# Score and causal-mask matmuls of the prompt attention: order, column split and accumulation flags

A Trainium2 kernel in raw Bass, reviewed for correctness before it was run.

## The reference

~~~python
import jax, jax.numpy as jnp
from jax import lax
import numpy as np
D_MODEL = 1024
BATCH = 1
SEQ = 1024
DEPTH = 1
DEC_BATCH = 8
DEC_SEQ = 1
PAST_LEN = 4096
PAGE_SIZE = 128
N_HEADS = 8
HEAD_DIM = 64
ATT_DIM = N_HEADS * HEAD_DIM
CONV_DIM = D_MODEL - ATT_DIM
CONV_GROUPS = 8
CONV_WIDTH = 3
Q_BLOCK = 128
EPS = 1e-6
SB_BIAS_INIT = -8.0
PROJ_WIDTHS = (CONV_DIM, CONV_DIM, CONV_DIM, CONV_DIM, ATT_DIM, ATT_DIM, ATT_DIM, ATT_DIM)
PROJ_DIM = 4 * CONV_DIM + 4 * ATT_DIM
kernel_name = "hymba_shortconv_stickbreaking_decode_step"
def _rmsnorm(x, g):
    xf = x.astype(jnp.float32)
    y = xf * lax.rsqrt(jnp.mean(xf * xf, axis=-1, keepdims=True) + EPS)
    return (y * g.astype(jnp.float32)).astype(x.dtype)
def _split_points():
    pts, acc = [], 0
    for w in PROJ_WIDTHS[:-1]:
        acc += w
        pts.append(acc)
    return pts
def _stick_breaking(q, k, v, b_sb, q_pos, k_pos):
    z = jnp.einsum('bqhd,bkhd->bhqk', q, k).astype(jnp.float32) * (HEAD_DIM ** -0.5)
    z = z + b_sb.astype(jnp.float32)[None, :, None, None]
    mask = k_pos[None, :] < q_pos[:, None]
    log_keep = jnp.where(mask, jax.nn.log_sigmoid(-z), 0.0)
    after = lax.cumsum(log_keep, axis=3, reverse=True) - log_keep
    a = jnp.where(mask, jnp.exp(jax.nn.log_sigmoid(z) + after), 0.0)
    return jnp.einsum('bhqk,bkhd->bqhd', a.astype(v.dtype), v)
def _prompt_attend(q, k, v, b_sb):
    B, S, H, Dh = q.shape
    nb = S // Q_BLOCK
    qb = q.reshape(B, nb, Q_BLOCK, H, Dh).transpose(1, 0, 2, 3, 4)
    k_pos = jnp.arange(S, dtype=jnp.int32)
    def block(args):
        q_blk, i = args
        q_pos = i * Q_BLOCK + jnp.arange(Q_BLOCK, dtype=jnp.int32)
        return _stick_breaking(q_blk, k, v, b_sb, q_pos, k_pos)
    o = lax.map(block, (qb, jnp.arange(nb, dtype=jnp.int32)))
    return o.transpose(1, 0, 2, 3, 4).reshape(B, S, H, Dh)
def _sample_attend(q, k, v, b_sb, pool_k, pool_v, page_table):
    Bd, L, H, Dh = q.shape
    past = page_table.shape[1] * pool_k.shape[1]
    past_k = pool_k[page_table].reshape(Bd, past, H, Dh)
    past_v = pool_v[page_table].reshape(Bd, past, H, Dh)
    kk = jnp.concatenate([past_k, k], axis=1)
    vv = jnp.concatenate([past_v, v], axis=1)
    q_pos = past + jnp.arange(L, dtype=jnp.int32)
    k_pos = jnp.arange(past + L, dtype=jnp.int32)
    return _stick_breaking(q, kk, vv, b_sb, q_pos, k_pos)
def _mixer_layer(x, c, conv_prev, attend, w_ada, b_ada, g_pre, w_in, conv_w,
                 g_conv, b_sb, g_attn, w_out, g_post):
    Bsz, L, _ = x.shape
    shift, scale, gate = jnp.split(jax.nn.silu(c) @ w_ada + b_ada, 3, axis=-1)
    h = _rmsnorm(x, g_pre) * (1 + scale[:, None]) + shift[:, None]
    p = h @ w_in
    hc, bc, cc, gc, q, k, v, ga = jnp.split(p, _split_points(), axis=-1)
    u = cc * hc
    u_pad = jnp.concatenate([conv_prev.astype(u.dtype), u], axis=1)
    conv_y = sum(conv_w[i] * u_pad[:, i:i + L] for i in range(CONV_WIDTH))
    new_conv = u_pad[:, L:]
    ya = _rmsnorm(bc * conv_y, g_conv) * jax.nn.silu(gc)
    q = q.reshape(Bsz, L, N_HEADS, HEAD_DIM)
    k = k.reshape(Bsz, L, N_HEADS, HEAD_DIM)
    v = v.reshape(Bsz, L, N_HEADS, HEAD_DIM)
    o = attend(q, k, v, b_sb).reshape(Bsz, L, ATT_DIM)
    yb = _rmsnorm(o, g_attn) * jax.nn.silu(ga)
    m = jnp.concatenate([ya, yb], axis=-1) @ w_out
    y = x + gate[:, None] * _rmsnorm(m, g_post)
    return y, k, v, new_conv
def setup_inputs(seed: int = 0) -> dict:
    key = jax.random.key(seed)
    ks = jax.random.split(key, 20)
    n_pages = PAST_LEN // PAGE_SIZE
    n_used = DEC_BATCH * n_pages
    n_pool = n_used + max(1, n_used // 4)
    f32 = jnp.float32
    D = D_MODEL
    page_table = jax.random.permutation(ks[0], n_pool)[:n_used].reshape(DEC_BATCH, n_pages).astype(jnp.int32)
    return {
        "x_prompt": jax.random.normal(ks[1], (BATCH, SEQ, D), f32),
        "x_sample": jax.random.normal(ks[2], (DEC_BATCH, DEC_SEQ, D), f32),
        "c_prompt": jax.random.normal(ks[3], (BATCH, D), f32),
        "c_sample": jax.random.normal(ks[4], (DEC_BATCH, D), f32),
        "cache_k": jax.random.normal(ks[5], (DEPTH, n_pool, PAGE_SIZE, N_HEADS, HEAD_DIM), f32),
        "cache_v": jax.random.normal(ks[6], (DEPTH, n_pool, PAGE_SIZE, N_HEADS, HEAD_DIM), f32),
        "state_conv": jax.random.normal(ks[7], (DEPTH, DEC_BATCH, CONV_WIDTH - 1, CONV_DIM), f32),
        "page_table": page_table,
        "w_ada": jax.random.normal(ks[8], (DEPTH, D, 3 * D), f32) * (0.5 * D ** -0.5),
        "b_ada": jax.random.normal(ks[9], (DEPTH, 3 * D), f32) * 0.02,
        "g_pre": 1.0 + 0.01 * jax.random.normal(ks[10], (DEPTH, D), f32),
        "w_in": jax.random.normal(ks[11], (DEPTH, D, PROJ_DIM), f32) * D ** -0.5,
        "conv_w": jax.random.normal(ks[12], (DEPTH, CONV_WIDTH, CONV_DIM), f32) * CONV_WIDTH ** -0.5,
        "g_conv": 1.0 + 0.01 * jax.random.normal(ks[13], (DEPTH, CONV_DIM), f32),
        "b_sb": SB_BIAS_INIT + 0.1 * jax.random.normal(ks[17], (DEPTH, N_HEADS), f32),
        "g_attn": 1.0 + 0.01 * jax.random.normal(ks[14], (DEPTH, ATT_DIM), f32),
        "w_out": jax.random.normal(ks[15], (DEPTH, CONV_DIM + ATT_DIM, D), f32) * (CONV_DIM + ATT_DIM) ** -0.5,
        "g_post": 1.0 + 0.01 * jax.random.normal(ks[16], (DEPTH, D), f32),
    }
def reference(x_prompt, x_sample, c_prompt, c_sample, cache_k, cache_v, state_conv,
              page_table, w_ada, b_ada, g_pre, w_in, conv_w, g_conv, b_sb, g_attn, w_out, g_post):
    xp, xs = x_prompt, x_sample
    kp_l, vp_l, cp_l, ks_l, vs_l, cs_l = [], [], [], [], [], []
    for l in range(DEPTH):
        weights = (w_ada[l], b_ada[l], g_pre[l], w_in[l], conv_w[l], g_conv[l],
                   b_sb[l], g_attn[l], w_out[l], g_post[l])
        conv0 = jnp.zeros((xp.shape[0], CONV_WIDTH - 1, CONV_DIM), xp.dtype)
        xp, kp, vp, cp = _mixer_layer(xp, c_prompt, conv0, _prompt_attend, *weights)
        pool_k, pool_v = cache_k[l], cache_v[l]
        attend_s = lambda q, k, v, b, pk=pool_k, pv=pool_v: _sample_attend(q, k, v, b, pk, pv, page_table)
        xs, ksn, vsn, csn = _mixer_layer(xs, c_sample, state_conv[l], attend_s, *weights)
        kp_l.append(kp); vp_l.append(vp); cp_l.append(cp)
        ks_l.append(ksn); vs_l.append(vsn); cs_l.append(csn)
    return (xp, xs, jnp.stack(kp_l), jnp.stack(vp_l), jnp.stack(cp_l),
            jnp.stack(ks_l), jnp.stack(vs_l), jnp.stack(cs_l))
_drawn_inputs = setup_inputs
def setup_inputs(seed=0):
    import zlib
    import numpy as np
    out = dict(_drawn_inputs(seed))
    spreads = {}
    factors = {'g_pre': 4.568, 'g_conv': 8.0, 'b_sb': 7.991, 'g_attn': 8.0, 'g_post': 8.0}
    for name, (base, spread) in spreads.items():
        noise = np.random.default_rng([zlib.crc32(name.encode()), seed]).standard_normal(out[name].shape)
        drawn = base * np.exp(spread * noise) if base else spread * noise
        out[name] = __import__('jax').numpy.asarray(drawn.astype(out[name].dtype))
    for name, factor in factors.items():
        out[name] = (out[name] * factor).astype(out[name].dtype)
    return out
~~~

## The kernel before

This version passed the check below.

Parts that the change does not touch are left out, as marked.

~~~python
from contextlib import ExitStack
import concourse.bass as bass
from concourse import mybir
F32 = mybir.dt.float32
BF16 = mybir.dt.bfloat16
F32R = mybir.dt.float32r
I32 = mybir.dt.int32
ALU = mybir.AluOpType
ACT = mybir.ActivationFunctionType
AX_X = mybir.AxisListType.X
P = 128
D = 1024
KT = D // P
SEQ = 1024
TT = SEQ // P
NB = 8
NT = SEQ + NB
NTP = SEQ + 32
CH = NT // 3
HALF = 512
GROUPS = HALF // P
HD = 64
NH = 8
QC = 512
PAGES = 32
NPAIR = PAGES // 2
NQUAD = PAGES // 4
EPS = 1e-6
CLAMP = 40.0
HIDE = -2.0 ** 100
ADA_AT = (6, 14)
OUT_UNITS = 2 * TT
WO_ORDER = [0, 4, 1, 5, 2, 6, 3, 7]
LAST_QUADS = (1, 2, 4, 6, 8, 9)
LAST_PV = 10
SAMPLE_AT = OUT_UNITS - 3
POOL_CONSTS = 9
SLOTS = 32
ACT_SET = "natural_log_exp_and_others"
Q_, K_, V_, GC_, GA_, HC_, CC_, BC_ = range(8)
PART = [4, 5, 6, 3, 7, 0, 2, 1]
PJ = 24
MS = 7
M_QB0, M_KN0, M_KN1, M_KNS, M_QB1, M_CUM0, M_CUM1 = range(MS)
PARTS = [(t, 0, t + 1) for t in range(4)]
for t in range(4, TT):
    PARTS += [(t, t - 3, 4), (t, 0, t - 3)]
UNITS = [(t, b0, nb, h) for t, b0, nb in PARTS for h in range(2)]
NU = len(UNITS)
CARRIED = [u for u, (t, b0, nb, h) in enumerate(UNITS) if t >= 4 and b0 == 0]
CARRIES = [u for u, (t, b0, nb, h) in enumerate(UNITS) if b0 > 0]
R_BA, R_GP, R_CW, R_GC, R_GA, NPAR = 0, 16, 24, 36, 40, 44
LINKS = 8
KS = ((range(0, 1), range(1, 2)), (range(2, 6), range(6, 8)))
# ... lines 55 to 61 left out
def stick_breaking_mixer(nc, x_prompt, x_sample, c_prompt, c_sample, cache_k, cache_v, state_conv,
# ... lines 63 to 66 left out
    with ctx:
        ctx.enter_context(nc.allow_non_contiguous_dma(reason="per-channel rows of 512 bytes"))
        def sb(name, shape, dt=F32):
            return ctx.enter_context(nc.sbuf_tensor(name, shape, dt))
        def sem(name):
            return ctx.enter_context(nc.semaphore(name))
# ... lines 73 to 75 left out
        wsl = sb("wsl", [P, 2, KT, P])
        qT = sb("qT", [P, SEQ])
        kT = sb("kT", [P, NT])
        vN = sb("vN", [P, TT, P])
        gcb = sb("gcb", [P, NT])
# ... lines 81 to 113 left out
        nones = sb("nones", [P, P], F32R)
        unseen = sb("unseen", [P, P], BF16)
        ident_b = sb("ident_b", [P, P], BF16)
        ones = sb("ones", [P, P])
        par = sb("par", [P, NPAR])
# ... lines 119 to 135 left out
        ps = ctx.enter_context(nc.psum_tensor("ps", [P, 8, HALF], F32))
        Z, OB, PJB, DB, MB = 0, 3, 4, 6, 7
# ... lines 138 to 157 left out
        qsel_ready = sem("qsel_ready")
        z_full = sem("z_full"); zc_ready = sem("zc_ready"); exp_done = sem("exp_done")
        ln_done = sem("ln_done"); rise_ready = sem("rise_ready")
        scan_done = sem("scan_done"); carry_ready = sem("carry_ready"); lw_ready = sem("lw_ready")
# ... lines 162 to 192 left out
        def wo(k):
            early = {WO_ORDER[0]: qT[:, :], WO_ORDER[1]: sp[:, :, :].rearrange("p h c -> p (h c)"),
                     WO_ORDER[2]: wsl[:, 0, :, :].rearrange("p k c -> p (k c)")}
            return early.get(k, hT[:, k, 0:D])
# ... lines 197 to 208 left out
        N_SMALL = 9
        def run_groups(eng, body, last_differs=False):
            body(0, True, False)
            if last_differs:
                with eng.Fori(1, GROUPS - 1) as g:
                    body(g, False, False)
                body(GROUPS - 1, False, True)
            else:
                with eng.Fori(1, GROUPS) as g:
                    body(g, False, False)
        block = ctx.enter_context(nc.Block())
        @block.sync
        def _(sp_e):
# ... lines 222 to 225 left out
            ADA_FREE = {2: 1, 3: 2, 4: 3, 5: 4, 7: 5}
# ... lines 227 to 273 left out
            def load_v(seq, rr, used):
                numbers = pair_numbers(seq, 2 * rr)
                if used is not None:
                    sp_e.wait_ge(v_used, used)
                load_pair(vring[:, rr % 4], cache_v, numbers, v_full[rr % 4])
            def load_quad(g, first, t):
                parity, quad = quad_of(t)
                if quad is not None and not (first and parity == 1):
                    for rr in (2 * quad, 2 * quad + 1):
                        load_v(2 * g - parity, rr, None if first and quad < 2 else 16 * g - 8 * parity + quad - 1)
            def body(g, first, last):
                for t in range(SLOTS):
                    numbers = pair_numbers(2 * g + t // 16, 2 * (t % 16))
                    if not (first and t < 4):
                        sp_e.wait_ge(prod_ready, 32 * g + t - 3)
                    load_pair(kring[:, t % 4], cache_k, numbers, k_full[t % 4])
# ... lines 290 to 305 left out
            def last_values(rrs):
                for rr in rrs:
                    load_v(NB - 1, rr, NQUAD * (NB - 1) + rr // 2 - 1)
            sp_e.wait_ge(z_full, NU * GROUPS)
            load_wo(WO_ORDER[0])
            sp_e.wait_ge(scan_done, NU * GROUPS)
# ... lines 312 to 358 left out
        def _(pool):
            pool.memset(ident[:, :], 0.0).then_inc(pool_const, 1)
            pool.memset(tri, -1.0).then_inc(pool_const, 1)
            pool.memset(half[:, :], -0.5).then_inc(pool_const, 1)
            pool.memset(unseen[:, :], HIDE).then_inc(pool_const, 1)
            pool.memset(ident_b[:, :], 0.0).then_inc(pool_const, 1)
            pool.wait_ge(pool_const, 5)
            pool.affine_select(out=ident[:, :], in_=ident[:, :], compare_op=ALU.not_equal, fill=1.0, base=0,
                               pattern=[[-1, P]], channel_multiplier=1).then_inc(pool_const, 1)
            pool.affine_select(out=tri, in_=tri, compare_op=ALU.is_ge, fill=0.0, base=0,
                               pattern=[[-1, P]], channel_multiplier=1).then_inc(pool_const, 1)
            pool.affine_select(out=unseen[:, :], in_=unseen[:, :], compare_op=ALU.is_ge, fill=0.0, base=0,
                               pattern=[[-1, P]], channel_multiplier=1).then_inc(pool_const, 1)
            pool.affine_select(out=ident_b[:, :], in_=ident_b[:, :], compare_op=ALU.not_equal, fill=1.0, base=0,
                               pattern=[[-1, P]], channel_multiplier=1).then_inc(pool_const, 1)
            pool.wait_ge(var_ready, 2)
            pool.tensor_tensor(rs[:, 0:TT], ss[:, 0:TT], half[:, 0:TT], ALU.pow).then_inc(rstd_ready, 1)
            pool.tensor_tensor(rs[0:NB, TT:TT + 1], ss[0:NB, TT:TT + 1], half[0:NB, 0:1], ALU.pow).then_inc(rstd_ready, 1)
            def decode_scores(g, k, first):
                pool.wait_ge(red_done, 32 * g + 16 * (k + 1))
                if not (first and k == 0):
                    pool.wait_ge(d_a, 2 * g + k)
                pool.tensor_tensor(zb[:, :].rearrange("p (h r) -> p h r", h=NH), zd[:, k],
# ... lines 382 to 394 left out
            def body(g, first, last):
                for t in range(SLOTS):
                    if t % 16 == 0:
                        pool.wait_ge(ms_free, MS * g + (M_QB1 if t else M_QB0) + 1)
                    pool.wait_ge(k_full[t % 4], 32 * (8 * g + t // 4 + 1))
                    if not (first and t < 2):
                        pool.wait_ge(red_done, 32 * g + t - 1)
                    pool.tensor_tensor(
# ... lines 403 to 429 left out
        def _(act):
# ... lines 431 to 468 left out
            def evac(g, first, last, m):
                act.wait_ge(pj_full, PJ * g + m + 1)
                if m % 3 == 2 and 2 <= m <= 17:
                    load_w(g, m // 3 + 2)
                if m in (20, 23) and not last:
                    load_w(g + 1, m // 3 - 6)
                src = ps[:, PJB + m % 2, :]
                if m < 3:
                    n = CH if m < 2 else SEQ - 2 * CH
                    cols = slice(CH * m, CH * m + n)
                    run(qT[:, cols], src[:, 0:n], ACT.Copy, pj_free, scale=HD ** -0.5)
                elif m < 6:
                    run(kT[:, CH * (m - 3):CH * (m - 2)], src[:, 0:CH], ACT.Copy, pj_free)
                elif m < 8:
                    if m == 6 and not first:
                        act.wait_ge(vout, 16 * g)
                    run(vN[:, 4 * (m - 6):4 * (m - 5), :], src.rearrange("p (t c) -> p t c", t=4), ACT.Copy, pj_free)
                elif m == 8:
                    run(vS[:, bass.ds(g * P, P)], src[0:NB, 0:P], ACT.Copy, pj_free)
                else:
                    s, c = (m - 9) // 3, (m - 9) % 3
                    buf, off = ((gcb, 0), (gab, 0), (hcb, 0), (ub, 2), (bcb, 0))[s]
                    if m == 9 and not first:
                        act.wait_ge(group_done, g)
                    run(buf[:, off + CH * c:off + CH * (c + 1)], src[:, 0:CH], ACT.Copy, pj_free)
# ... lines 494 to 514 left out
            def decode_a(g, k, first):
                act.wait_ge(ms_free, MS * g + (M_CUM1 if k else M_CUM0) + 1)
                if not (first and k == 0):
                    act.wait_ge(v_used, 16 * g + NQUAD * k)
                run(apad[:, :, :], zb[:, :].rearrange("p (h r) -> p h r", h=NH), ACT.Exp, d_a)
            def weights(g, u, first):
                act.wait_ge(lwT_full, NU * g + u + 1)
                if not (first and u < 4):
                    act.wait_ge(pv_done, NU * g + u - 3)
                run(av[:, u % 4, 0:P * UNITS[u][2]], ps[:, Z + u % 3, 0:P * UNITS[u][2]], ACT.Exp, a_ready)
            def body(g, first, last):
                act.preload_act_table_set(ACT_SET)
                for t in range(SLOTS + 1):
                    u = t - 8
                    if 0 <= u < NU:
                        lo, head = first_col(u), UNITS[u][3]
                        act.wait_ge(zc_ready, NU * g + u + 1)
                        if not (first and u < 2):
                            act.wait_ge(lw_ready, NU * g + u - 1)
                        run(rise[:, u % 2, lo:QC], ps[:, Z + u % 3, 0:QC - lo], ACT.Relu, rise_ready,
# ... lines 535 to 567 left out
                run(gab[:, 0:SEQ], hcb[:, 0:SEQ], ACT.Square, sq_done)
            run_groups(act, body, last_differs=True)
            act.wait_ge(ss_rstd, 1)
            for n in range(OUT_UNITS):
# ... lines 572 to 595 left out
        def _(v):
# ... lines 597 to 658 left out
            PRO = links[0]
# ... lines 660 to 684 left out
            def body(g, first, last):
# ... lines 686 to 714 left out
                for t in range(SLOTS):
# ... lines 716 to 736 left out
                    if t == 13:
                        seq_q_copy(g, 1)
                    if t == 16 and not first:
                        own_heads(1)
                    if t == 17:
                        if not first:
                            own_heads_copy(1)
                        decode_clamp(0)
# ... lines 745 to 787 left out
            def clamp(g, u, first):
                lo, h = first_col(u), UNITS[u][3]
                v.wait_ge(z_full, NU * g + u + 1)
                if not (first and u < 3):
                    v.wait_ge(lwT_full, NU * g + u - 2)
                v.tensor_scalar(zc[:, u % 3, lo:QC], ps[:, Z + u % 3, 0:QC - lo],
# ... lines 794 to 831 left out
                v.wait_ge(d_oT, NB)
                v.tensor_copy(osT[:, :, NB - 1:NB], ps[:, DB, 0:GROUPS].unsqueeze(2)).then_inc(d_free, 1)
                v.wait_ge(d_free, NB)
                blk = lambda k: tmp[:, 32 * k:32 * k + 32].rearrange("p (g b) -> p g b", g=GROUPS)
                chan = lambda row: par[:, row:row + GROUPS].unsqueeze(2).to_broadcast([P, GROUPS, NB])
                lk(v.tensor_tensor(blk(2), stT[:, :, :, 0], chan(R_CW), ALU.mult))
                lk(v.tensor_tensor(blk(4), stT[:, :, :, 1], chan(R_CW + 4), ALU.mult))
                lk(v.tensor_tensor(blk(2), blk(2), blk(4), ALU.add))
                lk(v.tensor_tensor(blk(4), samp[:, 0], chan(R_CW + 8), ALU.mult))
                lk(v.tensor_tensor(blk(2), blk(2), blk(4), ALU.add))
                lk(v.tensor_tensor(blk(2), blk(2), samp[:, 1], ALU.mult))
                v.tensor_copy(blk(3), osT[:, :, :]).then_inc(e_w, 1)
                v.wait_ge(e_w, 1)
                lk(v.tensor_tensor(blk(4), blk(2), chan(R_GC), ALU.mult))
                lk(v.tensor_tensor(blk(5), blk(3), chan(R_GA), ALU.mult))
                v.tensor_tensor(blk(6), blk(4), samp[:, 2], ALU.mult).then_inc(e_ysT, 1)
                v.tensor_tensor(blk(7), blk(5), samp[:, 3], ALU.mult).then_inc(e_ysT, 1)
                v.wait_ge(conv_ps, 1)
                lk(v.tensor_copy(om[0:NB, :], ps[0:NB, DB, :]))
                v.tensor_copy(qb[0:2, 0, :], ps[0:2, MB, :]).then_inc(conv_sb, 1)
            def decode_mean():
                v.wait_ge(ss_ps, 2)
                v.tensor_scalar(ss[0:NB, 16:18], ps[0:NB, MB, 16:18], 1.0 / HALF, EPS, ALU.mult, ALU.add)\
                    .then_inc(ss_var, 1)
            def sample_mix():
                v.wait_ge(ss_rstd, 2)
                v.wait_ge(s_rows, 4)
                lk(v.tensor_scalar(sA, sA, rs[0:NB, 16:17], None, ALU.mult))
                v.scalar_tensor_tensor(sA, sB, rs[0:NB, 17:18], sA, ALU.mult, ALU.add).then_inc(s_mix, 1)
            def sample_var():
                v.wait_ge(s_sq, 1)
                v.tensor_scalar(ss[0:NB, 22:23], ss[0:NB, 28:29], EPS, None, ALU.add).then_inc(s_var, 1)
            def sample_out():
                v.wait_ge(s_rstd, 1)
                lk(v.scalar_tensor_tensor(sA, sA, rs[0:NB, 22:23], gps, ALU.mult, ALU.mult))
                v.wait_ge(xr_full[TT % 4], 16 * (TT // 4 + 1))
                v.tensor_tensor(sA, sA, kring[0:NB, TT % 4].rearrange("p j c -> p (j c)"), ALU.add).then_inc(ys_ready, 1)
            v.wait_ge(ss_rstd, 1)
            for n in range(OUT_UNITS):
                t, j = divmod(n, 2)
                if n == LAST_PV:
                    last_sequence()
                if n == LAST_PV + 1:
                    decode_rows()
                if n == LAST_PV + 3:
                    decode_mean()
                if n == SAMPLE_AT + 1:
                    sample_mix()
                v.wait_ge(ma_ready, n + 1)
                if t >= 2 and j == 0:
                    v.wait_ge(msq, 2 * t - 2)
                half_cols = slice(HALF * j, HALF * (j + 1))
                v.scalar_tensor_tensor(mm_(t)[:, half_cols], ps[:, 2 * (n % 3) + 1, :], rs[:, 8 + t:9 + t],
                                       ma(t)[:, half_cols], ALU.mult, ALU.add).then_inc(m_ready, 1)
                if n == SAMPLE_AT + 1:
                    sample_var()
                    sample_out()
                if j == 0:
                    continue
                v.wait_ge(msq, 2 * t + 2)
                sq = 24 + 2 * (t % 2)
                v.scalar_tensor_tensor(ss[:, 20 + t % 2:21 + t % 2], ss[:, sq:sq + 1], EPS, ss[:, sq + 1:sq + 2],
                                       ALU.add, ALU.add).then_inc(m_var, 1)
                v.wait_ge(m_rstd, t + 1)
                if t >= 2:
                    v.wait_ge(y_out[t % 2], 16 * (t // 2))
                residual = kring[:, t % 4].rearrange("p j c -> p (j c)")
                for cols in ([slice(0, D)] if t < TT - 1 else [slice(0, HALF), slice(HALF, D)]):
                    lk(v.scalar_tensor_tensor(yo(t)[:, cols], mm_(t)[:, cols], rs[:, 20 + t % 2:21 + t % 2],
                                              gp[:, cols], ALU.mult, ALU.mult))
                    v.wait_ge(xr_full[t % 4], 16 * (t // 4 + 1))
                    v.tensor_tensor(yo(t)[:, cols], yo(t)[:, cols], residual[:, cols], ALU.add).then_inc(y_ready, 1)
        @block.tensor
        def _(pe):
            def mm(out, l, r, start, stop):
                return nc.tensor.matmul(out, l, r, start=start, stop=stop, skip_group_check=True)
            pe.wait_ge(pool_const, POOL_CONSTS)
            pe.wait_ge(c_silu, 1)
            for k in range(KT):
                last = nc.tensor.transpose(ps[:, MB, 9 * k:9 * k + 9], cwk[:, P * k:P * (k + 1)], ident[0:9, 0:9])
            last.then_inc(cT_full, 1)
            pe.wait_ge(small_in, 16 * N_SMALL)
            nc.tensor.transpose(ps[:, DB, 0:NPAR], parN, ident[0:NPAR, 0:NPAR])
            for g in range(GROUPS):
                last = nc.tensor.transpose(ps[:, DB, 64 + 16 * g:80 + 16 * g], stN[:, g, :], ident[0:16, 0:16])
            last.then_inc(par_full, 1)
            pe.wait_ge(dve_const, 13)
            pe.wait_ge(cT_copied, 1)
            def strips(bank, lhs, n):
                pe.wait_ge(ada_full[n % 2], 16 * (n // 2 + 1))
                for k in range(KT):
                    j = k % 4
                    last = mm(ps[32 * j:32 * j + 32, bank, :], lhs(k), ada_slot[n % 2][:, k, :], k < 4, k >= 4)
                return last
            def ada(n):
                if n >= 2:
                    pe.wait_ge(ada_copied, n - 1)
                strips(PJB + n % 2, lambda k: cT[:, k, :], n).then_inc(ada_ps, 1)
            ada(0)
            ada(1)
            pe.wait_ge(x_scaled, TT + 1)
            for n in range(2 * KT):
                if n in ADA_AT:
                    ada(2 + ADA_AT.index(n))
                if n >= 4:
                    pe.wait_ge(xT_dve if n % 2 else xT_act, (n - 4) // 2 + 1)
                for j in range(4):
                    last = nc.tensor.transpose(ps[:, n % 4, P * j:P * (j + 1)],
                                               xy[:, 4 * (n % 2) + j, P * (n // 2):P * (n // 2 + 1)], ident[:, :])
                last.then_inc(xT_full, 1)
            for k in range(KT):
                last = nc.tensor.transpose(ps[:, MB, P + NB * k:P + NB * (k + 1)], xs[:, P * k:P * (k + 1)],
                                           ident[0:NB, 0:NB])
            last.then_inc(xT_full, 1)
            pe.wait_ge(ada_copied, 4)
            pe.wait_ge(xT_sdve, 1)
            for k in range(2 * KT):
                last = mm(ps[:, MB, 256 + 9 * k:265 + 9 * k], ada_cols(P * k, P), e32[:, 0:9], True, True)
            last.then_inc(mod_ps, 1)
            pe.wait_ge(h_ready, 1)
            pe.wait_ge(par_copied, 2)
            strips(DB, lambda k: hT[:, k, SEQ:NTP], 4).then_inc(qs_ps, 1)
            pe.wait_ge(ada_copied, 4)
            def gate_strips(n):
                if n:
                    pe.wait_ge(gate_step, 3)
                else:
                    pe.wait_ge(qs_copied, 1)
                strips(DB, lambda k: cT[:, k, :], 5 + 2 * n).then_inc(ada_ps, 1)
            def gate_sums(n):
                pe.wait_ge(ada_copied, 5 + n)
                mm(ps[0:NB, DB, :], e32[:, 1:9], ada_cols(2048 + HALF * n, HALF), True, True).then_inc(gate_ps, 1)
                pe.wait_ge(gate_step, 3 * n + 1)
                mm(ps[:, DB, :], e32[:, 0:1].to_broadcast([P, P]), ada_cols(2048 + HALF * n, HALF), True, True)\
                    .then_inc(gate_ps, 1)
            def body(g, first, last_):
                def project(m, part, chunk, ks=range(KT)):
                    if first and part == Q_:
                        pe.wait_ge(h_ready, 1 + KT * (chunk + 1))
                    if ks[0] == 0:
                        if chunk == 0:
                            pe.wait_ge(w_full[part % 2], 16 * (4 * g + part // 2 + 1))
                        if not (first and m < 2):
                            pe.wait_ge(pj_free, PJ * g + m - 1)
                    for k in ks:
                        last = mm(ps[:, PJB + m % 2, 0:CH], wsl[:, part % 2, k, :], hT[:, k, CH * chunk:CH * (chunk + 1)],
                                  k == 0, k == KT - 1)
                    if ks[-1] == KT - 1:
                        last.then_inc(pj_full, 1)
                def values(m):
                    pe.wait_ge(pj_free, PJ * g + m - 1)
                    if m == 6:
                        pe.wait_ge(w_full[V_ % 2], 16 * (4 * g + V_ // 2 + 1))
                    if m < 8:
                        for j in range(4):
                            for k in range(KT):
                                t = 4 * (m - 6) + j
                                last = mm(ps[:, PJB + m % 2, P * j:P * (j + 1)], hT[:, k, P * t:P * (t + 1)],
                                          wsl[:, V_ % 2, k, :], k == 0, k == KT - 1)
                    else:
                        for k in range(KT):
                            last = mm(ps[0:NB, PJB + m % 2, 0:P], hT[:, k, SEQ:NT], wsl[:, V_ % 2, k, :], k == 0, k == KT - 1)
                    last.then_inc(pj_full, 1)
                def misc_ready(n):
                    if not (first and n == 0):
                        pe.wait_ge(ms_free, MS * g + n)
                def spread_q(k):
                    misc_ready(M_QB1 if k else M_QB0)
                    pe.wait_ge(qsel_ready, 2 * g + k + 1)
                    mm(ps[:, MB, :], ones[:, :], qsel[:, :], True, True).then_inc(ms_full, 1)
                def cumulate(k):
                    misc_ready(M_CUM1 if k else M_CUM0)
                    pe.wait_ge(d_sp, 2 * g + k + 1)
                    mm(ps[:, MB, 0:256], ntri[:, :].bitcast(F32), spd[:, :], True, True)
                    mm(ps[:, MB, 256:512], nones[:, :].bitcast(F32), spd[:, :], True, True).then_inc(ms_full, 1)
                def page_values(t):
                    parity, quad = quad_of(t)
                    if quad is None or (first and parity == 1):
                        return
                    value_quad(2 * g - parity, quad)
                def own_heads_T(parity):
                    pe.wait_ge(d_om, 2 * g - parity + 1)
                    heads_T(2 * g - parity)
                def scores(u):
                    t, b0, nb, _ = UNITS[u]
                    if u == 0:
                        pe.wait_ge(pj_free, PJ * g + 6)
                    if not (first and u < 2):
                        pe.wait_ge(a_ready, NU * g + u - 1)
                    diagonal = b0 + nb - 1 == t
                    for h in range(2):
                        rows_ = slice(HD * h, HD * (h + 1))
                        z = mm(ps[:, Z + (u + h) % 3, 0:P * nb], qT[rows_, P * t:P * (t + 1)],
                               kT[rows_, P * b0:P * (b0 + nb)], True, False)
                        if not diagonal:
                            z.then_inc(z_full, 1)
                    if diagonal:
                        for h in range(2):
                            mm(ps[:, Z + (u + h) % 3, P * (nb - 1):P * nb], unseen[:, :], ident_b[:, :], False, False)\
                                .then_inc(z_full, 1)
                def turn(u):
                    lo, nb = first_col(u), UNITS[u][2]
                    pe.wait_ge(lw_ready, NU * g + u + 1)
                    for j in range(nb):
                        last = nc.tensor.transpose(ps[:, Z + u % 3, P * j:P * (j + 1)],
                                                   zc[:, u % 3, lo + P * j:lo + P * (j + 1)], ident[:, :])
                    last.then_inc(lwT_full, 1)
                def outputs(u):
                    t, b0, nb, _ = UNITS[u]
                    pe.wait_ge(a_ready, NU * g + u + 2)
                    if u == 0:
                        pe.wait_ge(pj_free, PJ * g + 8)
                        if not first:
                            pe.wait_ge(ob_ready, g)
                    if u == 8:
                        pe.wait_ge(o_free, g + 1)
                    cols = slice(P * (t % 4), P * (t % 4 + 1))
                    for j in range(nb):
                        for h in range(2):
                            o = mm(ps[HD * h:HD * (h + 1), OB, cols], vN[:, b0 + j, HD * h:HD * (h + 1)],
                                   av[:, (u + h) % 4, P * j:P * (j + 1)],
                                   j == 0 and (t < 4 or b0 > 0), j == nb - 1 and b0 == 0)
                            if j == nb - 1:
                                o.then_inc(pv_done, 1)
                def key_rows(n):
                    misc_ready(M_KN0 + n)
                    if n < 2:
                        for j in range(4):
                            last = nc.tensor.transpose(ps[:, MB, P * j:P * (j + 1)],
                                                       kT[:, P * (4 * n + j):P * (4 * n + j + 1)], ident[:, :])
                    else:
                        last = nc.tensor.transpose(ps[0:NB, MB, 0:P], kT[:, SEQ:NT], ident[:, :])
                    last.then_inc(ms_full, 1)
                for t in range(8):
                    if t < 3:
                        project(t, Q_, t)
                    elif t < 6:
                        project(t, K_, t - 3)
                    else:
                        values(t)
                    if t == 2:
                        spread_q(0)
                    if first and t == 4:
                        gate_strips(0)
                    if first and t == 6:
                        gate_sums(0)
                    page_values(t)
                values(8)
                for t in range(8, SLOTS + 2):
                    u = t - 8
                    if u < NU and u % 2 == 0:
                        scores(u)
                    if u % 2 == 0 and u >= 4:
                        outputs(u - 4)
                    page_values(t)
                    if u < NU:
                        m, ks = 9 + u // 2, KS[u % 2]
                    else:
                        m, ks = 21 + u - NU, (range(0, 4), range(4, KT))
                    project(m, GC_ + (m - 9) // 3, (m - 9) % 3, ks[0])
                    if 1 <= u <= NU:
                        turn(u - 1)
                    project(m, GC_ + (m - 9) // 3, (m - 9) % 3, ks[1])
                    if t == 19:
                        cumulate(0)
                    if t in (8, 9, 10):
                        key_rows(t - 8)
                    if first and t == 9:
                        gate_strips(1)
                    if first and t == 12:
                        gate_sums(1)
                    if t == 12:
                        spread_q(1)
                    if t == 17 and not first:
                        own_heads_T(1)
                outputs(NU - 2)
                project(23, BC_, 2)
                own_heads_T(0)
                cumulate(1)
            def value_quad(seq, quad):
                if quad == 0:
                    pe.wait_ge(d_a, seq + 1)
                    if not (isinstance(seq, int) and seq == 0):
                        pe.wait_ge(d_free, seq)
                for rr in (2 * quad, 2 * quad + 1):
                    pe.wait_ge(v_full[rr % 4], v_fill(seq, rr))
                for j in range(4):
                    rr = 2 * quad + j // 2
                    last = mm(ps[32 * j:32 * j + NH, DB, :], apad[:, :, 4 * quad + j], vring[:, rr % 4, j % 2, :],
                              quad == 0, quad == NQUAD - 1)
                last.then_inc(v_used, 1)
            def v_fill(seq, rr):
                return 32 * (4 * seq + rr // 4 + 1)
            def heads_T(seq):
                for c in range(GROUPS):
                    last = mm(ps[:, DB, c:c + 1], om[:, P * c:P * (c + 1)], ones[:, 0:1], True, True)
                last.then_inc(d_oT, 1)
            run_groups(pe, body)
            def conv_rows():
                pe.wait_ge(d_free, NB)
                for c in range(GROUPS):
                    nc.tensor.transpose(ps[0:NB, DB, P * c:P * (c + 1)], samp[:, 0, c, :], ident[:, :])
                pe.wait_ge(ss_var, 1)
                for c in range(GROUPS):
                    last = nc.tensor.transpose(ps[0:2, MB, P * c:P * (c + 1)], tail[:, c, :], ident[:, :])
                last.then_inc(conv_ps, 1)
            def decode_sums():
                pe.wait_ge(conv_sb, 1)
                pe.wait_ge(e_exp, 1)
                for b in range(2):
                    for c in range(GROUPS):
                        last = mm(ps[0:NB, MB, 16 + b:17 + b], tmp[:, 32 * b + 8 * c:32 * b + 8 * c + 8], ones[:, 0:1],
                                  c == 0, c == GROUPS - 1)
                last.then_inc(ss_ps, 1)
            def out_unit(n, ks):
                t, j = divmod(n, 2)
                for k in ks:
                    for b in range(2):
                        if n == 0:
                            pe.wait_ge(wo_full[GROUPS * b + k], 16)
                        last = mm(ps[:, 2 * (n % 3) + b, :], yT[:, GROUPS * b + k, P * t:P * (t + 1)],
                                  wo(GROUPS * b + k)[:, HALF * j:HALF * (j + 1)], k == 0, k == GROUPS - 1)
                if k == GROUPS - 1:
                    last.then_inc(m_ps, 1)
            def sample_unit():
                pe.wait_ge(e_ysT, 2)
                for k in range(GROUPS):
                    for b in range(2):
                        for j in range(2):
                            strip = 32 * (2 * b + j)
                            last = mm(ps[strip:strip + NB, DB, :], tmp_s(b, k),
                                      wo(GROUPS * b + k)[:, HALF * j:HALF * (j + 1)], k == 0, k == GROUPS - 1)
                last.then_inc(s_ps, 1)
            pe.wait_ge(group_done, GROUPS - 1)
            for n in range(3):
                if n == 1:
                    pe.wait_ge(ob_ready, GROUPS)
                if n == 2:
                    pe.wait_ge(pj_free, PJ * GROUPS)
                out_unit(n, range(GROUPS - 1))
            pe.wait_ge(group_done, GROUPS)
            pe.wait_ge(ms_free, MS * GROUPS)
            for b, src in enumerate((ssa, ssb)):
                for t in range(TT):
                    last = mm(ps[:, MB, 8 * b + t:8 * b + t + 1], src[:, P * t:P * (t + 1)], ones[:, 0:1], True, True)
            last.then_inc(ss_ps, 1)
            value_quad(NB - 1, 0)
            value_quad(NB - 1, 1)
            for n in range(OUT_UNITS):
                if n >= 3:
                    pe.wait_ge(m_ready, n - 2)
                out_unit(n, range(GROUPS) if n >= 3 else [GROUPS - 1])
                if n in LAST_QUADS:
                    value_quad(NB - 1, 2 + LAST_QUADS.index(n))
                if n == LAST_PV:
                    pe.wait_ge(d_om, NB)
                    heads_T(NB - 1)
                if n == LAST_PV + 1:
                    conv_rows()
                if n == LAST_PV + 2:
                    decode_sums()
                if n == SAMPLE_AT:
                    sample_unit()
_INS = ["x_prompt", "x_sample", "c_prompt", "c_sample", "cache_k", "cache_v", "state_conv", "page_table",
        "w_ada", "b_ada", "g_pre", "w_in", "conv_w", "g_conv", "b_sb", "g_attn", "w_out", "g_post"]
_OUTS = [(1, SEQ, D), (NB, 1, D), (1, 1, SEQ, NH, HD), (1, 1, SEQ, NH, HD), (1, 1, 2, HALF),
         (1, NB, 1, NH, HD), (1, NB, 1, NH, HD), (1, NB, 2, HALF)]
def kernel(**inputs):
    import numpy as _np
    import concourse.bacc as _bacc
    from concourse import mybir as _mybir
    from concourse.bass_utils import run_bass_kernel_spmd as _run
    nc = _bacc.Bacc("TRN2", target_bir_lowering=False, num_devices=1, dynamic_dma_scratch_size=1024)
    nc.disable_value_cache = True
    arrays, args = {}, []
    for name in _INS:
        a = _np.ascontiguousarray(inputs[name])
        arrays[f"in_{name}_dram"] = a
        args.append(nc.dram_tensor(f"in_{name}_dram", a.shape, _mybir.dt.from_np(a.dtype), kind="ExternalInput").ap())
    for i, shape in enumerate(_OUTS):
        args.append(nc.dram_tensor(f"out_{i}_dram", shape, _mybir.dt.float32, kind="ExternalOutput").ap())
    stick_breaking_mixer(nc, *args)
    r = _run(nc, [arrays], core_ids=[0])
    return tuple(r.results[0][f"out_{i}_dram"] for i in range(len(_OUTS)))
~~~

## The change

The change builds the causally masked scores of a diagonal unit by writing the mask first. The large negative `unseen` block goes into the diagonal columns of the score bank, and the query-key product of that block is then accumulated on top. The earlier key blocks, which need no mask, become a self-contained matmul over their own columns. Mask work thus leaves the end of the chain, and each head signals `z_full` from its own last matmul.

~~~diff
--- before.py
+++ after.py
@@ -1018,18 +1018,21 @@
                         pe.wait_ge(pj_free, PJ * g + 6)
                     if not (first and u < 2):
                         pe.wait_ge(a_ready, NU * g + u - 1)
                     diagonal = b0 + nb - 1 == t
+                    if diagonal:
+                        for h in range(2):
+                            mm(ps[:, Z + (u + h) % 3, P * (nb - 1):P * nb], unseen[:, :], ident_b[:, :], True, False)
                     for h in range(2):
                         rows_ = slice(HD * h, HD * (h + 1))
-                        z = mm(ps[:, Z + (u + h) % 3, 0:P * nb], qT[rows_, P * t:P * (t + 1)],
-                               kT[rows_, P * b0:P * (b0 + nb)], True, False)
-                        if not diagonal:
-                            z.then_inc(z_full, 1)
-                    if diagonal:
-                        for h in range(2):
-                            mm(ps[:, Z + (u + h) % 3, P * (nb - 1):P * nb], unseen[:, :], ident_b[:, :], False, False)\
-                                .then_inc(z_full, 1)
+                        open_ = nb - 1 if diagonal else nb
+                        if open_:
+                            z = mm(ps[:, Z + (u + h) % 3, 0:P * open_], qT[rows_, P * t:P * (t + 1)],
+                                   kT[rows_, P * b0:P * (b0 + open_)], True, True)
+                        if diagonal:
+                            z = mm(ps[:, Z + (u + h) % 3, P * open_:P * nb], qT[rows_, P * t:P * (t + 1)],
+                                   kT[rows_, P * (b0 + open_):P * (b0 + nb)], False, True)
+                        z.then_inc(z_full, 1)
                 def turn(u):
                     lo, nb = first_col(u), UNITS[u][2]
                     pe.wait_ge(lw_ready, NU * g + u + 1)
                     for j in range(nb):
~~~

## The check

The check is the build for the chip, then a run in the instruction-level simulator with its race detector on. The run must end, and the outputs must be finite and agree with the reference within bounds. The ways it can end:

A. it passes
B. a data race: two accesses to the same memory (SBUF, PSUM or DRAM) that nothing orders, a PSUM bank conflict among them
C. a semaphore race: a wait that different increments can meet, or an increment or clear that is not ordered with a wait and can change what the wait sees
D. deadlock or hang: instructions wait on each other for ever, whether the build finds the cycle, the simulator stops, or the run times out
E. NaN or inf turns up in an output or on the way
F. wrong values: finite, but they differ from the reference by more than the check allows
G. a read of memory that was never written or still holds another tile's data, or an access out of bounds
H. the build refuses the kernel: no space, an operand or instruction that the hardware rules do not allow, or a check of the builder such as low-precision accumulation
I. the chip stops the program with an error

## The review, before the run

**Trip shapes.** `scores(u)` runs for even `u` and fills banks `(u + h) % 3` for two heads. `PARTS` gives one diagonal pair per `t`. For `t` = 0 to 3 it has `b0 = 0, nb = t + 1`; for `t` = 4 to 7 it has `b0 = t - 3, nb = 4`. So `open_` is 0 for `t = 0`, then 1, 2, 3, and then 3 for every later `t`. The carried units `(t, 0, t - 3)` are not diagonal and keep one matmul.

**Accumulation bits: the place of least trust.** Take `t = 4`, one head, one bank:
1. The mask goes to columns 384:512 with `True, False`. Bits are cleared over the bank, then set on 384:512, and the data is the mask.
2. The open scores go to columns 0:384 with `True, True`. This is again a first matmul.
3. The diagonal scores go to 384:512 with `False, True`. They add where the bit is set and overwrite where it is clear.

The PSUM page of the Trainium skill states that a first matmul clears the written-bits of the whole 2 KiB bank on the quadrants it writes, whichever columns it names. One score bank is 512 fp32, which is exactly that region, and all three outputs cover all 128 partitions. Step 2 therefore clears the bits that step 1 set on 384:512. The mask data stays, but step 3 finds the bits clear and overwrites it. `-2.0 ** 100` is gone from the block.

The old order was safe. One first matmul over `0:P * nb` set every bit used, and the mask with `False, False` then added. Only `t = 0` survives the new order, because `open_` is 0 and step 2 is skipped. Seven of eight diagonal pairs per group lose their mask. `skip_group_check=True` keeps the group check from objecting to the interleaved groups.

The rest of the kernel respects the bank-wide rule. `out_unit` gives each `b` its own bank, and `strips` and `value_quad` use separate 32-partition quadrants. `outputs` finishes one `t` before the next opens in `OB`. Nothing there shows that a clear by columns alone would be enough.

**Effect on the result.** Queries in tiles 1 to 7 see their own key and later keys of their 128-block. The drawn `b_sb` is near -64, and `g_pre` near 4.6 gives scores a spread of roughly 25. About half a percent of keys therefore have positive logits. Over eight heads and some 64 extra keys, most rows gain one or more. Stick-breaking gives later keys the first share, and the wrong carry also enters the `b0 = 0` units. The attention RMS norm does not hide this. The scores remain ordinary finite numbers, so no NaN is expected; `x_prompt`'s output should miss the bounds.

**Checked and found safe**
- `z_full`: one increment per head in both forms, 2 per call, so waits at `NU * g + u + 1` still match.
- The first increment now comes before head 1's query-key matmuls. `clamp(u)` reads only bank `u % 3`, while head 1 writes another bank.
- Bank reuse: the early mask writes still follow `pe.wait_ge(a_ready, NU * g + u - 1)`, which covers units `u - 3` and `u - 2`, the last users of both banks.
- `unseen` and `ident_b` are covered by `pe.wait_ge(pool_const, POOL_CONSTS)`.
- `z` is always bound: a non-diagonal unit has `open_ = nb > 0`, and a diagonal unit always runs the second matmul.
- Slices: `kT` columns `P * b0` to `P * (b0 + nb)` are split without gap or overlap, and no matmul exceeds one bank.
- Numerics: were the accumulation to hold, `-2^100 + z` or `0 + z` would match the old order.
- Every column read was written, by overwrite, so there is no uninitialised read.
- No wait was added, so no new cycle.

Chances: A 12%, B 2%, C 1%, D 1%, E 2%, F 79%, G 1%, H 1%, I 1%.
Forecast: F.

## The result

The version gave wrong values.

~~~text
output 0 (1, 1024, 1024): relative error 4.096e-01 (under 2e-2 is asked for); farthest at (0, 782, 770): 7.98455810546875 for -26.961257934570312
output 1 (8, 1, 1024): relative error 2.048e-06 (under 2e-2 is asked for); farthest at (5, 0, 179): -4.422224521636963 for -4.4221906661987305
output 2 (1, 1, 1024, 8, 64): relative error 7.393e-07 (under 2e-2 is asked for); farthest at (0, 0, 432, 2, 9): 8.92242431640625 for 8.922399520874023
output 3 (1, 1, 1024, 8, 64): relative error 7.416e-07 (under 2e-2 is asked for); farthest at (0, 0, 142, 7, 42): 12.16877555847168 for 12.168754577636719
output 4 (1, 1, 2, 512): relative error 9.304e-07 (under 2e-2 is asked for); farthest at (0, 0, 0, 39): -76.36460876464844 for -76.36473083496094
output 5 (1, 8, 1, 8, 64): relative error 7.310e-07 (under 2e-2 is asked for); farthest at (0, 4, 0, 0, 38): -10.46876335144043 for -10.468778610229492
output 6 (1, 8, 1, 8, 64): relative error 7.088e-07 (under 2e-2 is asked for); farthest at (0, 4, 0, 5, 56): -17.162132263183594 for -17.16214942932129
output 7 (1, 8, 2, 512): relative error 1.084e-06 (under 2e-2 is asked for); farthest at (0, 1, 1, 161): -147.49185180664062 for -147.49160766601562
~~~

## The repair

A later version passed the same check. Against the failing version:

~~~diff
--- before.py
+++ after.py
@@ -1018,25 +1018,20 @@
                         pe.wait_ge(pj_free, PJ * g + 6)
                     if not (first and u < 2):
                         pe.wait_ge(a_ready, NU * g + u - 1)
                     diagonal = b0 + nb - 1 == t
                     if diagonal:
                         for h in range(2):
                             mm(ps[:, Z + (u + h) % 3, P * (nb - 1):P * nb], unseen[:, :], ident_b[:, :], True, False)
                     for h in range(2):
                         rows_ = slice(HD * h, HD * (h + 1))
-                        open_ = nb - 1 if diagonal else nb
-                        if open_:
-                            z = mm(ps[:, Z + (u + h) % 3, 0:P * open_], qT[rows_, P * t:P * (t + 1)],
-                                   kT[rows_, P * b0:P * (b0 + open_)], True, True)
-                        if diagonal:
-                            z = mm(ps[:, Z + (u + h) % 3, P * open_:P * nb], qT[rows_, P * t:P * (t + 1)],
-                                   kT[rows_, P * (b0 + open_):P * (b0 + nb)], False, True)
+                        z = mm(ps[:, Z + (u + h) % 3, 0:P * nb], qT[rows_, P * t:P * (t + 1)],
+                               kT[rows_, P * b0:P * (b0 + nb)], not diagonal, True)
                         z.then_inc(z_full, 1)
                 def turn(u):
                     lo, nb = first_col(u), UNITS[u][2]
                     pe.wait_ge(lw_ready, NU * g + u + 1)
                     for j in range(nb):
                         last = nc.tensor.transpose(ps[:, Z + u % 3, P * j:P * (j + 1)],
                                                    zc[:, u % 3, lo + P * j:lo + P * (j + 1)], ident[:, :])
                     last.then_inc(lwT_full, 1)
                 def outputs(u):
~~~

## Why

**The fault.** In the failing version a diagonal unit with `open_ > 0` sends three matmuls into one score bank, in this order for each head:

1. `unseen[:, :], ident_b[:, :], True, False` writes the mask to columns `P * (nb - 1):P * nb`.
2. `kT[rows_, P * b0:P * (b0 + open_)], True, True` writes the unmasked blocks to columns `0:P * open_`.
3. `kT[rows_, P * (b0 + open_):P * (b0 + nb)], False, True` is meant to add the diagonal block's scores to the mask.

Step 2 opens with the first-matmul flag again. The PSUM page of the Trainium skill says that this flag clears the written-bits of the whole 2 KiB bank on every quadrant written, not only of the columns named. One score bank is 512 fp32, which is 2 KiB, and the outputs span all 128 partitions. So the bits that step 1 set on the diagonal columns are gone. Step 3 finds them clear and overwrites the mask with bare scores.

**How the message comes about.** `unseen` puts `HIDE` on the query's own key and on later keys of its block. Without it those keys take part in stick-breaking. `open_` is 0 only for `t = 0`, so tiles 1 to 7 lose their mask.

The farthest element is at row 782, which is tile 6 (rows 768 to 895), row 14 in the tile. That query wrongly sees keys 14 to 127 of its own block. Tile 6 has `b0 = 3, nb = 4`, so `open_` is 3 and the fault applies.

Output 0 is off by 4.096e-01. Outputs 1 to 7 agree to about 2e-6 or better. They are the sample rows, the keys, the values and the convolution states, none of which is computed from the prompt scores. The values stay finite because the scores are ordinary numbers.

**The repair.** The mask loop is unchanged. What cures the fault is the single matmul over `0:P * nb` with `not diagonal` as its start flag. On a diagonal unit only the mask carries the first flag. Its clear covers the bank and its write sets the diagonal columns. The score matmul then adds on those columns and overwrites on the earlier ones, whose bits are clear. On a non-diagonal unit the flag is `True`, as before.

This is a cure and not a silenced check: mask and score are summed again. The passing run also supports the bank-wide clear, as the simulator models it. The earlier columns hold leftovers of a previous unit, written by matmuls and by the transposes of `turn`. A score matmul without the first flag would add to them, wherever their bits were still set, if the mask's clear had stopped at its own columns.

The stop flag `True` stands in both versions and plays no part. The same holds for the `z.then_inc(z_full, 1)` line, which both share and which fires once per head.

**Not settled.** The repair removes the column split and the second first flag together. Keeping the split and giving the open matmul `not diagonal` should work by the same rule, but that is not run. The error tile by tile is not shown, so neither a clean tile 0 nor each tile's share of the 0.41 can be read off.

## On a chip

Yes: the chip would give the same kind of wrong output and raise no error. This rests on the PSUM page, which reports as measured on trn2 that a second first matmul in a bank and quadrant clears an open group's bits, so that the group's next matmul overwrites its partial sum. No run on a chip is shown.

## The review in hindsight

The review named the fault and the letter. The deciding step was to write out the three matmuls of one bank in issue order with their flags and to ask what step 2 does to the bits of columns it does not write: "Step 2 therefore clears the bits that step 1 set on 384:512."

It then counted for which tiles step 2 exists, and found that `open_` is 0 only for `t = 0`. It also estimated from the drawn inputs that the exposed keys matter, which spoke against a pass by luck. The prediction that `x_prompt`'s output would miss its bounds was borne out.

One statement goes further than anything shown: "`skip_group_check=True` keeps the group check from objecting to the interleaved groups." No run without that argument is shown. The fault itself does not depend on it.

## What to carry to other kernels

When a change reorders or splits matmuls that share a PSUM bank, list them in issue order with their start flags and track the written-bits of the whole bank, not of each output's columns. Between the first write of a group and its last accumulation, no other matmul on the same bank and any of the same quadrants may carry the first flag, even on disjoint columns. In the repaired diagonal unit one first flag per bank serves, because the mask spans all 128 partitions and so clears every quadrant that the score matmul writes: the score matmul then adds where the mask wrote and overwrites elsewhere. A first flag on fewer quadrants would leave the bits of the others as they were. On the chip a slip here raises no error and shows only as wrong numbers against a reference, so the flags are worth checking by reading.
